# A change to a kernel

A Trainium2 kernel in raw Bass. Each change is traced through the code before it is run; then its result is given, and at the end why.

## The inputs

From the reference program:

~~~python
D_MODEL = 2048
BATCH = 1
SEQ = 256
DEPTH = 1
HEAD_DIM = 64
N_MIXERS = 4
GROUP_WIDTH = D_MODEL // N_MIXERS
N_HEADS = GROUP_WIDTH // HEAD_DIM
NSA_KV_HEADS = 2
NSA_GQA = N_HEADS // NSA_KV_HEADS
CMP_LEN = 32
CMP_STRIDE = 16
SLC_LEN = 64
SLC_TOP = 16
WINDOW = 512
FORCE_BONUS = 1.0e3
N_BUCKETS = 32
MAX_DISTANCE = 1024
CONV_W = 3
CHUNK = 128
Q_BLOCK = 128
D_FF = -(-8 * D_MODEL // (3 * 256)) * 256
NEG_INF = -1.0e30
A_Q_COLS = N_HEADS * HEAD_DIM
A_KV_COLS = 6 * NSA_KV_HEADS * HEAD_DIM
A_GATE_COLS = 3 * N_HEADS
B_COLS = 3 * GROUP_WIDTH
C_COLS = 2 * GROUP_WIDTH
D_COLS = 3 * GROUP_WIDTH
SPLIT_POINTS = (A_Q_COLS, A_Q_COLS + A_KV_COLS, A_Q_COLS + A_KV_COLS + A_GATE_COLS, A_Q_COLS + A_KV_COLS + A_GATE_COLS + B_COLS, A_Q_COLS + A_KV_COLS + A_GATE_COLS + B_COLS + C_COLS)
W_IN_COLS = SPLIT_POINTS[-1] + D_COLS
DEPTH_2 = 2
GRID_W = 64
N_MIXERS_2 = 2
BLOCK_Q = 128
ROPE_THETA = 10000.0
RMS_EPS = 1e-6
LN_EPS = 1e-5
A_HEADS = 16
A_KV_HEADS = 4
def setup_inputs(seed=0):
    out = dict(first_inputs(seed))
    for name, value in second_inputs(seed + 1).items():
        if name != "x":
            out[name + "_2"] = value
    return out
def setup_inputs(seed=0):
    import zlib
    import numpy as np
    out = dict(_drawn_inputs(seed))
    spreads = {}
    factors = {'q_gain': 4.786, 'k_gain': 4.59, 'attn_q_gain_2': 23.227, 'attn_k_gain_2': 25.2}
    for name, (base, spread) in spreads.items():
        noise = np.random.default_rng([zlib.crc32(name.encode()), seed]).standard_normal(out[name].shape)
        drawn = base * np.exp(spread * noise) if base else spread * noise
        out[name] = __import__('jax').numpy.asarray(drawn.astype(out[name].dtype))
    for name, factor in factors.items():
        out[name] = (out[name] * factor).astype(out[name].dtype)
    return out
~~~

## The kernel

This version passes the check below. Parts that the changes do not touch are left out, as marked.

~~~python
import math
from contextlib import ExitStack
import numpy as np
import concourse.bass as bass
from concourse import mybir
F32 = mybir.dt.float32
F32R = mybir.dt.float32r
ALU = mybir.AluOpType
ACT = mybir.ActivationFunctionType
AX = mybir.AxisListType.X
P = 128
T = 256
J = T // P
# ... lines 14 to 32 left out
AKV, AD = 4, 128
RH, RD, RV = 8, 256, 512
# ... lines 35 to 39 left out
ACROSS = 4 * 4 * 16
# ... lines 41 to 53 left out
PLAN = stream_plan()
def two_blocks(nc, A, out):
# ... lines 56 to 58 left out
    def at(name, off, shape, dt=F32):
        n = 4
        for s in shape[1:]:
            n *= s
        assert base + off + n <= limit, (name, off, n)
        return nc.alloc_sbuf_tensor_at(name, shape, dt, offset=base + off)
    KB = 1024
# ... lines 66 to 74 left out
    R0 = S0 + 2560 + 2560
# ... lines 76 to 135 left out
    kTa = at("kTa", E0, [P, J, AKV, P])
# ... lines 137 to 141 left out
    qTa = at("qTa", E0 + 36 * KB, [P, 2, J, 4, P])
    gA = at("gA", E0 + 44 * KB, [P, J, W])
    PA = at("PA", E0 + 48 * KB, [P, 2, J, T])
    PTa = [at("PTa0", R0 + 8 * KB, [P, 2, J, 2, P]), at("PTa1", E0 + 52 * KB, [P, 2, J, 2, P])]
    pS = [at("pS0", R0 + 12 * KB, [P, 2, W]), at("pS1", R0 + 28 * KB, [P, 2, W])]
    tS = at("tS", E0 + 68 * KB, [P, J, W])
    oaS = [at("oaS0", E0 + 24 * KB, [P, J, W]), at("oaS1", E0 + 28 * KB, [P, J, W])]
    oaT = [at("oaT0", E0 + 32 * KB, [P, J, 4, P]), at("oaT1", E0 + 24 * KB, [P, J, 4, P])]
    oA = at("oA", E0 + 56 * KB, [P, AKV, J, W])
    gn = at("gn", E0 + 72 * KB, [P, 4, P])
    X3 = at("X3", R0 + 32 * KB, [P, J, D])
    xr3 = at("xr3", R0 + 48 * KB, [P, 2, J, W])
    lnG = at("lnG", R0 + 56 * KB, [P, D])
    lnB = at("lnB", R0 + 64 * KB, [P, D])
    T2dH = at("T2dH", R0, [P, RH * 4, T], F32R)
    T2dL = at("T2dL", R0 + 32 * KB, [P, RH * 4, T], F32R)
# ... lines 158 to 164 stand in the diff
    rTL = at("rTL", G0 + 32 * KB, [P, J, 4, P], F32R)
    rTs = at("rTs", G0 + 32 * KB, [P, J, 4, P])
    oS = at("oS", R0 + 28 * KB, [P, J, W])
    oT = at("oT", R0 + 60 * KB, [P, J, 4, P])
    vH = at("vH", G0 + 36 * KB, [P, J, W], F32R)
    vL = at("vL", G0 + 20 * KB, [P, J, W], F32R)
    SM = at("SM", G0 + 24 * KB, [P, 2, T])
    SMH = at("SMH", G0 + 26 * KB, [P, 2, T], F32R)
    SML = at("SML", G0 + 40 * KB, [P, 2, T], F32R)
    oR = at("oR", G0 + 24 * KB, [P, J, W])
    gR = at("gR", G0 + 28 * KB, [P, J, W])
    X4 = at("X4", G0, [P, J, D])
    xr4 = at("xr4", G0 + 16 * KB, [P, 2, J, W])
    lnG2 = at("lnG2", G0 + 24 * KB, [P, D])
    lnB2 = at("lnB2", G0 + 32 * KB, [P, D])
    dpos = at("dpos", R0 + 16 * KB, [P, 2, T])
    dneg = at("dneg", R0 + 18 * KB, [P, 2, T])
    mt = at("mt", R0 + 20 * KB, [P, 2, 2 * T])
    lg = at("lg", R0 + 24 * KB, [P, 8, 2 * RH])
    whi2 = at("whi2", R0 + 72 * KB, [P, SPLITS, HALF, W], F32R)
    wlo2 = at("wlo2", R0 + 88 * KB, [P, SPLITS, HALF, W], F32R)
    whi3 = at("whi3", 64 * KB, [P, SPLITS, HALF, W], F32R)
    wlo3 = at("wlo3", 80 * KB, [P, SPLITS, HALF, W], F32R)
    used = [0]
# ... lines 189 to 214 left out
    def sem(name):
        return ctx.enter_context(nc.semaphore(name))
    landed = [sem(f"landed{n}") for n in range(RAWS)]
    hi_ready, lo_ready, mm_done = sem("hi_ready"), sem("lo_ready"), sem("mm_done")
    acc_out = [sem("acc_out0"), sem("acc_out1")]
    tb_full, tb_hi, tb_done = sem("tb_full"), sem("tb_hi"), sem("tb_done")
    act_c, dve_c, pool_c = sem("act_chain"), sem("dve_chain"), sem("pool_chain")
    ret_c, reta_c = sem("ret_chain"), sem("reta_chain")
    x_in = [sem(f"x_in{n}") for n in range(FB + 1)]
    w_first, x_act, x_dve, ssx_ps = sem("w_first"), sem("x_act"), sem("x_dve"), sem("ssx_ps")
    rest_in, par_in, w1_in = (sem(x) for x in ("rest_in", "par_in", "w1_in"))
    ms1, rs1 = sem("ms1"), sem("rs1")
    warm_set, w_second, q_hi, q_lo = (sem(x) for x in ("warm_set", "w_second", "q_hi", "q_lo"))
    bias_in = sem("bias_in")
    zd_ready, msk_in = sem("zd_ready"), sem("msk_in")
    nsa_ms, nsa_rs, nsa_qk, z_T, zz_ready = (sem(x) for x in ("nsa_ms", "nsa_rs", "nsa_qk", "z_T", "zz_ready"))
    qk_T, qkT_out, cmp1, hT_ready, cmp2 = (sem(x) for x in ("qk_T", "qkT_out", "cmp1", "hT_ready", "cmp2"))
    kcn_ready, kc_T, kcT_out = (sem(x) for x in ("kcn_ready", "kc_T", "kcT_out"))
    cs_full, cs_sub, cs_exp, pc_ready, pc_T, pcT_out = (
        sem(x) for x in ("cs_full", "cs_sub", "cs_exp", "pc_ready", "pc_T", "pcT_out"))
    gexp, s_full, s_max, s_exp, p_norm, p_T, pT_out, nsa_pv, nsa_o = (
        sem(x) for x in ("gexp", "s_full", "s_max", "s_exp", "p_norm", "p_T", "pT_out", "nsa_pv", "nsa_o"))
    d_T, dT_out, z_full, d_log, d_sp, d_arg, d_cap, d_a, d_pv, d_o = (
        sem(x) for x in ("d_T", "dT_out", "z_full", "d_log", "d_sp", "d_arg", "d_cap", "d_a", "d_pv", "d_o"))
    sg_in, sg_ready, cv_ms, cv_rs, cv_ready, sgu_full, oc_ready = (
        sem(x) for x in ("sg_in", "sg_ready", "cv_ms", "cv_rs", "cv_ready", "sgu_full", "oc_ready"))
    conv_c = sem("conv_chain")
    cw_in, ob_ready, gg_in, g_sq, g_ms, g_rs, mixed_ready = (
        sem(x) for x in ("cw_in", "ob_ready", "gg_in", "g_sq", "g_ms", "g_rs", "mixed_ready"))
    pad_ready = sem("pad_ready")
    sq_dve, sq_in, sq_hi = sem("sq_dve"), sem("sq_in"), sem("sq_hi")
    gF_in, xg2, x1_sq = (sem(x) for x in ("gF_in", "xg2", "x1_sq"))
    xr1_in, x1_st, xr3_in, xr4_in = ([sem(f"{x}{n}") for n in range(2)] for x in ("xr1_in", "x1_st", "xr3_in", "xr4_in"))
# ... lines 248 to 262 stand in the diff
            self.eng, self.s, self.n, self.base = eng, s, 0, 0
        def link(self, ins):
            ins.then_inc(self.s, 1)
            self.n += 1
            self.eng.wait_ge(self.s, self.base + self.n)
    def half_no(ph, c, hf, i):
        before, per = PLAN[ph][:2]
        q = 2 * (before + c) + hf
        return (q if isinstance(i, int) and i == 0 else i * (2 * per) + q), (2 * c + hf) % SPLITS
    def place(ph, c, hf, i):
        h, first = 2 * c + hf, isinstance(i, int) and i == 0
        if ph == "out2" and h >= 2 * PLAN[ph][1] - SPLITS:
# ... lines 275 to 280 left out
    def load(eng, ph, c, srcs, i=0):
        before, per, _, _, _ = PLAN[ph]
# ... lines 283 to 290 left out
    def land(eng, ph, c, i):
        _, _, start, body, incs = PLAN[ph]
        v = start[c % RAWS] + sum(incs[c % RAWS:c + 1:RAWS])
        eng.wait_ge(landed[c % RAWS], v if isinstance(i, int) and i == 0 else i * body[c % RAWS] + v)
    def split_hi(eng, ph, c, hf, n=W, i=0):
# ... lines 296 to 298 left out
        hi_, _, depth = place(ph, c, hf, i)
# ... lines 300 to 303 left out
    def split_lo(eng, ph, c, hf, n=W, i=0):
        q, s = half_no(ph, c, hf, i)
        hi_, lo, _ = place(ph, c, hf, i)
# ... lines 307 to 309 left out
    def products(eng, ph, c, hf, TH, TL, kt0, blk, n=W, first=False, last=False, i=0):
# ... lines 311 to 319 left out
        hi_, lo, _ = place(ph, c, hf, i)
# ... lines 321 to 329 left out
    def products_of(eng, j, ph, c, hf, TH, TL, kt0, blk, first=False, last=False, done=None):
# ... lines 331 to 333 left out
        hi_, lo, _ = place(ph, c, hf, 0)
# ... lines 335 to 344 left out
    def block_done(eng, ph, c, i=0):
        q, _ = half_no(ph, c, 1, i)
# ... lines 347 to 362 left out
    def group_across(eng, squares, turned, r, landed_):
        src = squares[r * 32:(r + 1) * 32, :].rearrange("p (x b t) -> p x b t", b=4, t=32)
        for b in range(4):
            dst = turned[b * 32:(b + 1) * 32, :].rearrange("p (x r t) -> p x r t", r=4, t=32)
            eng.dma_start(dst[:, :, r, :], src[:, :, b, :]).then_inc(landed_, 16)
    def line3(t):
        return t.rearrange("p a b -> p (a b)")
    def line4(t):
        return t.rearrange("p a b c -> p (a b c)")
    def line5(t):
        return t.rearrange("p a b c d -> p (a b c d)")
    def block_across(eng, n, squares, turned, r):
        if r == 0:
            eng.wait_ge(sq_dve, n * 3 + 2)
        group_across(eng, line3(squares), line4(turned), r, sq_in)
    def turned_hi(eng, n, dst, turned, blocks):
        eng.wait_ge(sq_in, blocks * ACROSS)
# ... lines 380 to 403 left out
    TB = {"mix": 0, "out1": 8, "down": 10, "in2": 12, "out2": 16, "ret": 24}
    def where1(c):
        return (c % 2, c // 2) if c < PAIRED else (c // 4, c % 4)
    def last1(b):
        return PAIRED - 2 + b if b < 2 else 4 * b + 3
    X_AT = {0: [("kt", n) for n in range(4)], 2: [("kt", n) for n in range(4, 8)], 5: [("sq", 0)],
            6: [("kt", n) for n in range(8, 12)], 7: [("sq", 1)], 8: [("sq", 2)], 9: [("kt", n) for n in range(12, 16)],
            11: [("sq", 3)]}
    X_DONE = {step: n + 1 for n, step in enumerate(step for p in sorted(X_AT) for step in X_AT[p])}
    BLOCKS2 = [("q", 0), ("k", 0), ("v", 0), ("q", 1), ("q", 2), ("q", 3), ("g", 0), ("g", 1), ("g", 2), ("g", 3)]
    COL2 = {"q": 0, "k": D, "v": D + W, "g": D + 2 * W}
    ROT = [(0, 11, "q", 0), (1, 19, "k", 0), (3, 35, "q", 1), (4, 43, "q", 2), (5, 51, "q", 3)]
# ... lines 416 to 422 stand in the diff
    NU = 2 * NH
    CONV = 66
    MIX = [(0, Aq), (1, Bb), (3, Dq), (2, Cu)]
    MIX_TR = [-4, -2, 0, 0, 2, 3, 4, 5]
    def mix_bank(n):
        return (6, 6, 6, 7, 6, 7, 6, 7)[n]
    def ubank(u):
        return bank[4 + u % 2]
    def zbank(k):
        return bank[4 + k % 3]
    def head_cols(h, j):
        return slice((2 * (h % 4) + j) * HD, (2 * (h % 4) + j + 1) * HD)
# ... lines 435 to 441 left out
    def _(sp):
# ... lines 443 to 447 left out
        sp.dma_start(xT[:, 0:HALF, :], A["x_t"][:, 0:HALF, :]).then_inc(x_in[0], 16)
        sp.dma_start(raw[:, 0, 0, :], first[:, 0, :]).then_inc(w_first, 16)
        sp.dma_start(xT[:, HALF:CK, :], A["x_t"][:, HALF:CK, :]).then_inc(x_in[1], 16)
        sp.dma_start(raw[:, 0, HALF:CK, :], first[:, HALF:CK, :]).then_inc(landed[0], 16)
        for c in range(1, 4 * NB1):
            b, cc = where1(c)
            col, n, _ = BLOCKS1[b]
            if c in (2, 4, 5):
                n_ = {2: 1, 4: 2, 5: 3}[c]
                ks = slice(CK * n_, CK * n_ + CK)
                sp.dma_start(xT[:, ks, :], A["x_t"][:, ks, :]).then_inc(x_in[n_ + 1], 16)
            load(sp, "in1", c, [(0, n, chunk(A["w_in"][0], cc, col, n))])
        for c in range(16):
            load(sp, "out1", c, [(0, W, chunk(A["w_out"][0], MIX[c % 4][0], c // 4 * W))])
        for c in range(8):
            w = A["w_ffn_gate"] if c < 4 else A["w_ffn_up"]
            load(sp, "ffn", c, [(0, W, chunk(w[0], c % 4, 0))])
        with sp.Fori(1, NF) as f:
            for c in range(8):
                w = A["w_ffn_gate"] if c < 4 else A["w_ffn_up"]
                load(sp, "ffn", c, [(0, W, dyn(w[0], c % 4, f * W))], f)
                if c >= 4:
                    block_across(sp, f + (SQ["ffn"] - 1), sg, avT, c - 4)
        for c in range(44):
            load(sp, "down", c, [(0, W, chunk(A["w_ffn_down"][0], c % 11, c // 11 * W))])
            if 4 <= c % 11 < 8:
                b = c // 11
                block_across(sp, SQ["down"] + b - 1, sg, avT, c % 11 - 4)
        def probs_across(k):
            sp.wait_ge(p_sq, 2 * k + 2)
            if k >= 2:
# ... lines 479 to 499 stand in the diff
                across2(4 * b + cc)
        for c in range(16):
            b, cc = OUT2[c]
            load(sp, "out2", c, [(0, W, chunk(A["attn_w_out_2"][0], cc, b * W))])
            across2(40 + c)
        def ret(i, first):
            for c in range(24):
                e, w, kc = c // 12, A["ret_w_in_2"][0], c % 4
                if c % 12 < 4:
                    load(sp, "ret", c, [(0, RD, dyn(w, kc, i * (2 * RD) + e * RD, RD)),
                                        (RD, 2 * RD, dyn(w, kc, i * (2 * RD) + (D + e * RD), RD))], i)
                else:
                    off = 2 * D + (0 if c % 12 < 8 else RH * RV) + e * RV
                    load(sp, "ret", c, [(0, W, dyn(w, kc, i * (2 * RV) + off))], i)
                if 6 <= c % 12 < 10 and (e or not first):
                    block_across(sp, i * 2 + (SQ["ret"] + e - 1), oS, oT, c % 12 - 6)
# ... lines 516 to 522 stand in the diff
        for c in range(32):
            load(sp, "out3", c, [(0, W, chunk(A["ret_w_out_2"][0], c % 8, c // 8 * W))])
        n = 0
        for j in range(J):
            for fb in range(FB):
                n += 1
                sp.wait_ge(x4_ready, n)
                cs = slice(fb * W, (fb + 1) * W)
                sp.dma_start(rows(out[0])[:, j, cs], X4[:, j, cs]).then_inc(out_st, 16)
        sp.wait_ge(out_st, 16 * n)
    @block.gpsimd
    def _(pool):
# ... lines 535 to 572 left out
        for b in range(FB):
# ... lines 574 to 580 left out
            if b < FB - 1:
                pool.wait_ge(sq_dve, 3 * (SQ["out1"] + b) + 2)
                for r in range(4):
                    group_across(pool, line3(sg), line4(avT), r, o_in)
        for n in range(2):
            pool.wait_ge(x1_st[n], 32)
        for b in range(FB):
# ... lines 588 to 591 left out
            if b == 1:
                for n, g in enumerate((A["attn_q_gain_2"], A["attn_k_gain_2"])):
                    pool.dma_start(gn[:, n, :], spread(g, P)).then_inc(tab_in, 16)
                    for q in range(4):
                        pool.dma_start(gn[:, 2 + n, 32 * q:32 * q + 32],
                                       bass.AP(g.tensor, 32 * (q ^ 1), [[0, P], [1, 32]])).then_inc(tab_in, 16)
            pool.dma_start(xr2[:, :, :], rows(scr_x1)[:, :, cs]).then_inc(xr2_in, 16)
            if b == FB - 1:
                pool.wait_ge(mm_done, 2 * PLAN["in2"][0])
                for n in range(2):
                    pool.dma_start(tabs[2 * n][:, :, :], A["rope_c"]).then_inc(tab_in, 16)
                    pool.dma_start(tabs[2 * n + 1][:, :, :], A["rope_s"]).then_inc(tab_in, 16)
# ... lines 604 to 617 stand in the diff
                for r in range(4):
                    group_across(pool, line3(oaS[g]), line4(oaT[g]), r, o_in)
        pool.wait_ge(tb_done, TB["out2"])
        for b in range(FB):
            if b == 2:
                pool.dma_start(lnG[:, :], spread(A["ln_gain_2"][0], D)).then_inc(ln_in, 16)
                pool.dma_start(lnB[:, :], spread(A["ln_bias_2"][0], D)).then_inc(ln_in, 16)
            if b >= 2:
# ... lines 626 to 647 stand in the diff
            pool.dma_start(xr4[:, b % 2, :, :], rows(scr_x3)[:, :, b * W:(b + 1) * W]).then_inc(xr4_in[b % 2], 16)
    @block.scalar
    def _(act):
        ch = Chain(act, act_c)
        def rstd(ms, ms_sem, n, done):
            act.wait_ge(ms_sem, n)
            ch.link(act.activation(ms, ms, ACT.Ln))
            act.activation(ms, ms, ACT.Exp, scale=-0.5).then_inc(done, 1)
        def table_exp():
            act.preload_act_table_set("natural_log_exp_and_others")
        def table_silu():
            act.preload_act_table(ACT.Silu)
# ... lines 660 to 672 left out
        def out1_block(b):
            _, n, dst = BLOCKS1[b]
# ... lines 675 to 803 left out
        for p in range(8 * NB1):
# ... lines 805 to 809 left out
            for what, n in X_AT.get(p, ()) if p else ():
                (x_hi_of if what == "kt" else x_square)(n)
# ... lines 812 to 824 left out
        def x1_hi(b):
            act.wait_ge(o_in, (b + 1) * ACROSS)
# ... lines 827 to 845 left out
        def ffn(f, first):
            for h in range(16):
# ... lines 848 to 862 left out
                if h == 11:
                    block_done(act, "ffn", 3, f)
                    if not first:
                        act.wait_ge(sq_in, f * ACROSS)
# ... lines 867 to 880 left out
        def exps(g, a):
            u = 4 * g + a
            act.wait_ge(a_max, u + 1)
            if u >= 2:
                act.wait_ge(p_sq, u - 1)
            if u >= 4:
                act.wait_ge(a_O, 2 * u - 6)
            for j in range(J):
                c = 2 * (u % 4) + j
                act.activation(PA[:, u % 2, j, :], bank[6][:, j * T:(j + 1) * T], ACT.Exp, bias=nmx[:, c:c + 1],
                               accum_out=nsum[:, c:c + 1]).then_inc(a_exp, 1)
        def in2_at(p):
# ... lines 893 to 895 left out
            for b, (kind, g) in enumerate(BLOCKS2):
                if p == 8 * b + 11:
                    B = BLK["in2"] + b
                    if kind == "g":
                        table_silu()
                    block_done(act, "in2", 4 * b + 3)
                    dst = {"q": xq, "k": xq, "v": vA, "g": gA}[kind]
                    n_rot = [r[0] for r in ROT]
                    if kind in "qk" and n_rot.index(b):
                        act.wait_ge(rot, 3 * n_rot.index(b) - 2)
                    if kind == "g" and g:
                        act.wait_ge(a_og, 2 * g)
                    for j in range(J):
                        act.activation(dst[:, j, :], ACC[B % 2][j], ACT.Silu if kind == "g" else ACT.Copy).then_inc(acc_out[B % 2], 1)
                    if kind == "g":
                        table_exp()
            for n, (b, e, kind, g) in enumerate(ROT):
                if p == e:
                    act.wait_ge(acc_out[(BLK["in2"] + b) % 2], 2 * ((BLK["in2"] + b) // 2) + 2)
                    if n:
                        act.wait_ge(rot, 3 * n - 2)
# ... lines 917 to 919 left out
            for g in range(AKV):
                for a in range(4):
                    if p == S_AT[g] + 3 * a + 3:
                        exps(g, a)
                if g < 2 and p == (72, 77)[g]:
                    act.wait_ge(o_in, (FB + g) * ACROSS)
# ... lines 926 to 967 left out
        def ret(i, rc_, first):
# ... lines 969 to 983 left out
            for h in range(48):
# ... lines 985 to 989 left out
                    rc_.link(act.activation(lg[:, 1, :], lg[:, 0, :], ACT.Exp, scale=-math.log(2.0)))
                    rc_.link(act.activation(lg[:, 2, :], lg[:, 1, :], ACT.Copy, scale=-1.0, bias=1.0))
                    act.activation(lg[:, 5, :], lg[:, 2, :], ACT.Ln).then_inc(lg1, 1)
                if first and h >= 16 and h % 4 == 0:
                    m = h // 4 - 4
                    act.wait_ge(mt_ready, m + 1)
                    act.activation(MM[:, m, :, :], mt[:, m % 2, :].rearrange("p (s t) -> p s t", s=2), ACT.Exp).then_inc(mm_ready, 1)
                if p == 11:
                    block_done(act, "ret", 12 * e + 3, i)
                    B = BLK["ret"] + 3 * e
                    if not first or e:
                        act.wait_ge(sq_dve, i * 6 + (3 * (SQ["ret"] + e - 1) + 2))
# ... lines 1002 to 1009 stand in the diff
                    block_done(act, "ret", 12 * e + 7, i)
                    B = BLK["ret"] + 3 * e + 1
                    if not first or e:
                        act.wait_ge(r_out, i * 2 + e)
                    for j in range(J):
                        act.activation(vH[:, j, :], ACC[B % 2][j], ACT.Copy).then_inc(r_vH, 1)
                if p == 20:
                    act.wait_ge(r_prod, i * 2 + (e + 1))
                    act.activation(SMH[:, :, :], SM[:, :, :], ACT.Copy).then_inc(r_SMH, 1)
                if h == 24 or (h == 0 and not first):
                    rstd_(brs, r_ms, i * 2 + e, r_rs)
                    table_silu()
# ... lines 1022 to 1038 left out
        for b in range(FB):
            for h in range(16):
                split_hi(act, "out3", 8 * b + h // 2, h % 2)
                if b == 0 and h == 0:
                    rstd(brs, r_ms, RH, r_rs)
# ... lines 1044 to 1058 left out
    def _(dve):
# ... lines 1060 to 1262 left out
        for b in range(NB1):
            for h in range(8):
# ... lines 1265 to 1269 left out
                for what, n in X_AT.get(p, ()) if p else ():
                    (x_lo_of if what == "kt" else x_sum)(n)
# ... lines 1272 to 1279 left out
        def x1_block(b):
# ... lines 1281 to 1291 left out
            if b < FB - 1:
                dve.wait_ge(xg2, b + 1)
                if b:
                    dve.wait_ge(o_in, b * ACROSS)
# ... lines 1296 to 1381 left out
        def max_of(u):
            dve.wait_ge(a_S, u + 1)
            c = 2 * (u % 4)
            dve.tensor_reduce(nmx[:, c:c + 2], bank[6].rearrange("p (j s) -> p j s", j=J), AX, MAX, negate=True).then_inc(a_max, 1)
        def probs_turned(u):
            dve.wait_ge(a_exp, 2 * u + 2)
            dve.transpose(pS[u // 2 % 2][:, u % 2, :], PA[:, u % 2, :, :].rearrange("p j s -> p (j s)")).then_inc(p_sq, 1)
        def head_out(u):
            g, a = u // 4, u % 4
            dve.wait_ge(a_PV, u + 1)
            if u == 0:
                dve.wait_ge(x2_st, 16 * FB)
            c = 2 * (u % 4)
# ... lines 1395 to 1400 stand in the diff
            if p == 3:
                for j in range(J):
                    tr_dve(dve, TB["down"] + j, part(T1H, 3, j), part(T1L, 3, j), k=j)
            if p == 7:
                dve.wait_ge(tab_in, 16 * 14)
                for n in range(4):
                    stt(tabs[n][:, :, :], tabs[n][:, :, :], AD ** -0.5 if n < 2 else 1.0, rep(gn[:, (0, 2, 1, 3)[n], :], 0, J),
                        MUL, MUL).then_inc(rot_c, 1)
            for n, (b, e, kind, g) in enumerate(ROT):
                C_, S_ = (tabs[2 * (kind == "k") + m][:, :, :] for m in range(2))
                if p == e + 1:
                    dve.wait_ge(q_sq, n + 1)
# ... lines 1413 to 1418 left out
                    dve.wait_ge(q_norm, n + 1)
                    if n == 0:
                        dve.wait_ge(rot_c, 4)
                    for j in range(J):
                        o, v = (a[:, j, :].rearrange("p (h n s d) -> p h n s d", h=4, s=2, d=32) for a in (tb, xq))
                        t = S_[:, j, :].rearrange("p (n s d) -> p n s d", s=2, d=32)
                        for s in range(2):
                            tt(o[:, :, :, s, :], v[:, :, :, 1 - s, :], rep(t[:, :, s, :], 0, 4), MUL).then_inc(rot_c, 1)
                    tt(ta[:, :, :].rearrange("p j (h d) -> p j h d", h=4), xq[:, :, :].rearrange("p j (h d) -> p j h d", h=4),
                       rep(C_, 1, 4), MUL).then_inc(rot_c, 1)
                if p == e + 4:
                    dve.wait_ge(rot_c, 4 + 5 * n + 5)
# ... lines 1431 to 1448 stand in the diff
                    for j in range(J):
                        tt(oA[:, g, j, :], oA[:, g, j, :], gA[:, j, :], MUL).then_inc(a_og, 1)
                if g < 2 and p == 61 + 8 * g:
                    for j in range(J):
                        dve.wait_ge(a_og, 2 * g + j + 1)
                        dve.transpose(oaS[g][:, j, :], oA[:, g, j, :]).then_inc(sq_dve, 1)
                if g < 2 and p == (73, 78)[g]:
                    cols_ = slice(4 * g, 4 * g + 4)
                    turned_lo(dve, SQ["in2"] + g, T2cH[:, cols_, :], T2cL[:, cols_, :], oaT[g])
                for j in range(J):
# ... lines 1459 to 1464 stand in the diff
            B = BLK[ph] + b
            block_done(dve, ph, c)
            dve.wait_ge(res_in[b % 2], 16 * (b // 2 + 1))
            for j in range(J):
                stt(dst[:, j, b * W:(b + 1) * W], res[:, b % 2, j, :], ALPHA, ACC[B % 2][j], MUL, ADD).then_inc(acc_out[B % 2], 1)
            dve.wait_ge(acc_out[B % 2], 2 * (B // 2) + 2)
            for j in range(J):
                c = 6 * (FB * j + b)
                ch.link(dve.bn_stats(bst[:, c:c + 6], dst[:, j, b * W:(b + 1) * W]))
        def ln_sum(L, j):
            ph, cpb, dst, res, res_in = LN[L][:5]
            B, b = BLK[ph] + FB - 1, FB - 1
# ... lines 1477 to 1495 left out
            Bv, ready = LN[L][6:]
            cs_ = slice(fb * W, (fb + 1) * W)
            d = LN[L][2][:, j, cs_]
            stt(d, d, brs[:, j:j + 1], Bv[:, cs_], MUL, ADD).then_inc(ready, 1)
        def ln_piece(L, fb, j):
            ln_center(L, fb, j)
            ln_finish(L, fb, j)
        def ln_affine(L, fb, j, scaled):
            G, Bv, ready = LN[L][5:]
            cs_ = slice(fb * W, (fb + 1) * W)
            d = LN[L][2][:, j, cs_]
            dve.wait_ge(ln_xn, SCALED[L] + scaled)
# ... lines 1508 to 1513 stand in the diff
                if p == (16, 19, 27)[b]:
                    ln_block("out2", X3, xr3, xr3_in, b, OUT2_LAST[b])
        def x3_lo(n):
            fb, j = X3_ORDER[n]
            tr_dve(dve, TB["out2"] + n, part(T1H, fb, j), part(T1L, fb, j), (4, 5, 6, 7), n)
        def x3_affine(n, scaled):
            fb, j = X3_ORDER[n]
            ln_affine(0, fb, j, scaled)
        def ret_lo(h):
            split_lo(dve, "ret", h // 2, h % 2)
        for h in range(SPLITS):
            ret_lo(h)
# ... lines 1526 to 1551 left out
        def ret(i, rc_, first):
            def stats(n):
                dve.wait_ge(r_out, n + 1)
# ... lines 1555 to 1566 left out
                stt(brs, brs, 1.0 / RV, dif, MUL, ADD).then_inc(r_ms, 1)
            def norm(n):
                dve.wait_ge(r_rs, n + 1)
                for j in range(J):
                    ts(oR[:, j, :], bank[(7, 5)[j]], bag[:, 2 * j:2 * j + 1], brs[:, j:j + 1], SUB, MUL).then_inc(r_norm, 1)
            def gate(n, e, k):
                B = BLK["ret"] + 3 * e + 2
                dve.wait_ge(r_norm, n * 2 + 2)
                v = 2 * (B // 2) + 2 + 6 * k
                dve.wait_ge(acc_out[B % 2], i * 6 + v if not isinstance(i, int) else 6 * i + v)
                for j in range(J):
                    tt(oR[:, j, :], oR[:, j, :], gR[:, j, :], MUL).then_inc(r_og, 1)
            def squares(n):
                for j in range(J):
                    dve.wait_ge(r_og, n * 2 + (j + 1))
# ... lines 1582 to 1586 left out
            for h in range(48):
# ... lines 1588 to 1598 left out
                    rc_.link(tt(d_, d_, y, MUL))
                    rc_.link(tt(l_, l_, d_, MUL))
                    rc_.link(tt(e_, e_, y, MUL))
                    rc_.link(tt(l_, l_, e_, SUB))
                if first and h >= 15 and h % 4 == 3 and h < 15 + 4 * RH:
                    m = (h - 15) // 4
                    if m >= 2:
                        dve.wait_ge(mm_ready, m - 1)
                    b_ = mt[:, m % 2, :]
                    rc_.link(ts(b_, dpos[:, :, :].rearrange("p s t -> p (s t)"), lg[:, 5, m:m + 1], None, MUL))
                    stt(b_, dneg[:, :, :].rearrange("p s t -> p (s t)"), lg[:, 5, RH + m:RH + m + 1], b_, MUL, ADD).then_inc(mt_ready, 1)
                if p == 12:
# ... lines 1611 to 1617 stand in the diff
                            ins.then_inc(rc_.s, 1)
# ... lines 1619 to 1624 stand in the diff
                        dve.transpose(rb[:, j, :], xr[:, j, :]).then_inc(r_sq, 1)
                if p == 18:
                    dve.wait_ge(r_hi, i * 4 + (2 * e + 1))
                    tt(rTL[:, :, 0:2, :], rTs[:, :, 0:2, :], rTH[:, :, 0:2, :].bitcast(F32), SUB).then_inc(r_TL, 1)
                    dve.wait_ge(r_hi, i * 4 + (2 * e + 2))
                    stt(rTL[:, :, 2:4, :], rTs[:, :, 2:4, :], RD ** -0.5, rTH[:, :, 2:4, :].bitcast(F32), MUL, SUB).then_inc(r_TL, 1)
                if p == 19:
                    B = BLK["ret"] + 3 * e + 1
                    for j in range(J):
                        dve.wait_ge(r_vH, i * 4 + (2 * e + j + 1))
                        tt(vL[:, j, :], ACC[B % 2][j], vH[:, j, :].bitcast(F32), SUB).then_inc(acc_out[B % 2], 1)
                if p == 21:
                    dve.wait_ge(r_SMH, hd + 1)
                    tt(SML[:, :, :], SM[:, :, :], SMH[:, :, :].bitcast(F32), SUB).then_inc(r_SM, 1)
                if p == 20:
                    dve.wait_ge(r_S, hd + 1)
# ... lines 1641 to 1643 left out
                    tt(SM[:, :, :], bank[6].rearrange("p (s t) -> p s t", s=2), M_, MUL).then_inc(r_prod, 1)
# ... lines 1645 to 1652 left out
                if first and h == 30:
                    dve.wait_ge(x3_st, 16)
# ... lines 1655 to 1677 left out
        for b in range(FB):
            for h in range(16):
                split_lo(dve, "out3", 8 * b + h // 2, h % 2)
                if b == 0 and h == 0:
                    dve.wait_ge(r_rs, RH)
                    for j in range(J):
                        ts(oR[:, j, :], bank[(7, 5)[j]], bag[:, 2 * j:2 * j + 1], brs[:, j:j + 1], SUB, MUL).then_inc(r_norm, 1)
                if b == 0 and h == 4:
                    B = BLK["out3"] - 1
                    dve.wait_ge(r_norm, 2 * RH)
                    dve.wait_ge(acc_out[B % 2], 2 * (B // 2) + 2)
                    for j in range(J):
                        tt(oR[:, j, :], oR[:, j, :], gR[:, j, :], MUL).then_inc(r_og, 1)
# ... lines 1691 to 1707 left out
    def _(pe):
# ... lines 1709 to 1733 left out
        def scores(u):
            h, kind = u // 2, u % 2
# ... lines 1736 to 1738 left out
            mm(o[:, 0:P], qZ[:, h, 0:P], kT[:, kind, 0:P], start=True, stop=True)
            mm(o[:, P:3 * P], qZ[:, h, P:T], kT[:, kind, :], start=True, stop=True).then_inc(s_full, 1)
# ... lines 1741 to 1747 left out
        def values(h):
# ... lines 1749 to 1752 left out
            for j in range(J):
                o = bank[7][:, head_cols(h, j)]
                mm(o, PcT[:, 2 * h + j, :], VRC[:, g, :], start=True, stop=False)
                for kind in range(2):
                    for s in range(j + 1):
                        n, v = j + s, (Akv[:, s, 6 * HD:8 * HD], Akw[:, s, 2 * HD:4 * HD])[kind]
                        m = mm(o, PT[:, h % 2, kind, n * P:(n + 1) * P], v[:, g * HD:(g + 1) * HD], start=False,
                               stop=kind == 1 and s == j)
# ... lines 1761 to 1789 left out
        def mix_at(p):
# ... lines 1791 to 1804 left out
            if p == 31:
# ... lines 1806 to 1809 left out
                for kind in range(2):
                    for j in range(J):
                        o = (2 * kind + j) * P
                        m = pe.transpose(bank[4][:, o:o + P], TK[:, kind, j, :], ident)
# ... lines 1814 to 1932 left out
            for j in range(J):
                tr_pe(pe, TB["down"] + j, x2b[:, j, :], k=j)
        for b in range(FB):
            for h in range(22):
                if b == 0 and h == 0:
                    pe.wait_ge(sq_dve, 3 * (SQ["down"] - 1))
                if b == 0 and h == 20:
                    pe.wait_ge(sq_dve, 3 * SQ["down"])
                products(pe, "down", 11 * b + h // 2, h % 2, T2bH, T2bL, 4 * (h // 2), BLK["down"] + b, W, h == 0, h == 21)
        def in2_at(p):
            for g in range(AKV):
                for a in range(4):
# ... lines 1945 to 1957 stand in the diff
                        if u == 0:
                            B = BLK["in2"] + 2
                            pe.wait_ge(acc_out[B % 2], 2 * (B // 2) + 2)
                        if u >= 2:
                            pe.wait_ge(a_O, 2 * u - 2)
                        for j in range(J):
                            for s in range(2):
                                m = mm(bank[(5, 7)[u % 2]][:, j * P:(j + 1) * P], PTa[u // 2 % 2][:, u % 2, j, s, :],
                                       vA[:, s, g * P:(g + 1) * P], start=s == 0, stop=s == 1)
                        m.then_inc(a_PV, 1)
                for j in range(J):
                    if g >= 2 and p == OT_AT[g][j]:
                        pe.wait_ge(a_og, 2 * g + 2)
# ... lines 1971 to 2028 left out
        def ret(i, first):
            for h in range(48):
# ... lines 2031 to 2035 left out
                if p == 18:
                    pe.wait_ge(r_TL, hd * 2 + 2)
# ... lines 2038 to 2043 left out
                    m.then_inc(r_S, 1)
                if p == 21:
                    pe.wait_ge(r_SM, hd + 1)
# ... lines 2047 to 2049 left out
                    for j in range(J):
                        for s in range(2):
# ... lines 2052 to 2054 left out
                            m = mm(o, SML[:, s, js], vH[:, s, :], start=False, stop=s == 1)
                    m.then_inc(r_out, 1)
# ... lines 2057 to 2059 left out
        for b in range(FB):
            for h in range(16):
# ... lines 2062 to 2068 left out
                if b == 0 and h == 5:
                    pe.wait_ge(r_og, 2 * RH)
# ... lines 2071 to 2095 left out
def constants():
# ... lines 2097 to 2105 left out
    before = (p[:, None] < p[None, :]).astype(f)
# ... lines 2107 to 2109 left out
    for name, hd in (("rope", AD), ("rope2", RD)):
# ... lines 2111 to 2116 left out
        for k, t in (("c", np.cos(ang)), ("s", np.sin(ang) * sign)):
            c[f"{name}_{k}"] = np.ascontiguousarray(t.astype(f).reshape(J, P, hd).transpose(1, 0, 2))
# ... lines 2119 to 2124 left out
def kernel(**inputs):
# ... lines 2126 to 2131 left out
    for name, a in {**given, **laid, **constants()}.items():
        arrays[f"in_{name}"] = a
        args[name] = nc.dram_tensor(f"in_{name}", a.shape, mybir.dt.from_np(a.dtype), kind="ExternalInput").ap()
    out = nc.dram_tensor("out_0", (1, T, D), F32, kind="ExternalOutput").ap()
# ... lines 2136 to 2138 left out
~~~

## The check

Each version is built for the chip and then run in the instruction-level simulator with its race detector on. The run must end, and the outputs must be finite and agree with the reference within bounds. A version can fail by a data race, a semaphore race, a deadlock, NaN or inf, wrong values, a read of memory that it has not written, or a refusal by the build. The simulator fills memory that was never written with NaN and refuses most reads of bytes that still belong to an earlier tile.

## Change 1, to the kernel above

~~~diff
--- before.py
+++ after.py
@@ -158,7 +158,7 @@
     G0 = R0 + 64 * KB
     MM = at("MM", G0, [P, RH, 2, T])
     rc = at("rc", G0 + 16 * KB, [P, J, RD])
-    rs_ = at("rs_", G0 + 18 * KB, [P, J, RD])
+    rs_ = at("rs_", R0 + 104 * KB, [P, J, RD])
     xr = at("xr", G0 + 24 * KB, [P, J, W])
     rb = at("rb", G0 + 28 * KB, [P, J, W])
     rTH = at("rTH", G0 + 28 * KB, [P, J, 4, P], F32R)
@@ -248,15 +248,15 @@
     xr2_in, x2_st = sem("xr2_in"), sem("x2_st")
     tab_in, rot_c, q_ms, q_rs, rot, t_in, q_sq, q_norm = (
         sem(x) for x in ("tab_in", "rot_chain", "q_ms", "q_rs", "rot", "t_in", "q_sq", "q_norm"))
-    a_S, a_max, a_exp, p_sq, p_in, p_in2, o_in, a_PV, a_O, a_og = (
-        sem(x) for x in ("a_S", "a_max", "a_exp", "p_sq", "p_in", "p_in2", "o_in", "a_PV", "a_O", "a_og"))
+    a_S, a_max, a_exp, p_sq, p_in, p_in2, t_in2, o_in, a_PV, a_O, a_og = (
+        sem(x) for x in ("a_S", "a_max", "a_exp", "p_sq", "p_in", "p_in2", "t_in2", "o_in", "a_PV", "a_O", "a_og"))
     ln_in, ln_ms, ln_rs, x3_ready, x3_st = (
         sem(x) for x in ("ln_in", "ln_ms", "ln_rs", "x3_ready", "x3_st"))
     acc_j0, ln_nm, ln_xn = sem("acc_j0"), sem("ln_nm"), sem("ln_xn")
-    rr_in = sem("rr_in")
+    rr_in, rc_in = sem("rr_in"), sem("rc_in")
     dist_in, lg1, mt_ready, mm_ready = (sem(x) for x in ("dist_in", "lg1", "mt_ready", "mm_ready"))
-    r_sq, r_in, r_in2, r_hi, r_S, r_SM, r_out, r_ms, r_rs, r_norm, r_og, r_TL, r_vH, r_prod, r_SMH = (
-        sem(x) for x in ("r_sq", "r_in", "r_in2", "r_hi", "r_S", "r_SM", "r_out", "r_ms", "r_rs", "r_norm", "r_og", "r_TL", "r_vH", "r_prod", "r_SMH"))
+    r_sq, r_hi, r_S, r_SM, r_out, r_ms, r_rs, r_norm, r_og, r_TL, r_vH, r_prod, r_SMH = (
+        sem(x) for x in ("r_sq", "r_hi", "r_S", "r_SM", "r_out", "r_ms", "r_rs", "r_norm", "r_og", "r_TL", "r_vH", "r_prod", "r_SMH"))
     x4_ready, out_st = sem("x4_ready"), sem("out_st")
     class Chain:
         def __init__(self, eng, s):
@@ -416,7 +416,10 @@
     S_AT = [28, 43, 55, 67]
     OT_AT = {2: (78, 80), 3: (85, 87)}
     PAIR = [s + 6 * h for s in S_AT for h in range(2)]
-    QK_AT = [(11, 11, 12, 12), (15, 15, 16, 16), (23, 23, 25, 25), (27, 29, 30, 30), (32, 33, 35, 36)]
+    PV_AT = [39, 45, 54, 60, 66, 72, 78, 83]
+    QK_AT = [11, 15, 23, 27, 32]
+    POOL2 = [("qk", 0), ("qk", 1), ("p", 0), ("qk", 2), ("p", 1), ("qk", 3), ("p", 2), ("p", 3), ("qk", 4), ("p", 4), ("o", 0),
+             ("p", 5), ("o", 1), ("p", 6), ("p", 7)]
     SW = [(0, P), (P, 3 * P)]
     U0 = 41
     Z0 = U0 + 22
@@ -479,21 +482,20 @@
                 sp.wait_ge(a_PV, 2 * k - 2)
             for r in range(2):
                 group_across(sp, line3(pS[k % 2][:, :, :]), line4(PTa[k % 2].rearrange("p u j s t -> p (u j) s t")), r, p_in)
-        def rotated_across(n, r):
+        def rotated_across(n):
             _, _, kind, g = ROT[n]
-            if r == 0:
-                sp.wait_ge(rot, 3 * n + 3)
-                if kind == "q" and g >= 2:
-                    sp.wait_ge(a_S, 4 * g - 4)
-            group_across(sp, line3(tS), line4(kTa) if kind == "k" else line4(qTa[:, g % 2, :, :, :]), r, t_in)
+            sp.wait_ge(rot, 3 * n + 3)
+            if kind == "q" and g >= 2:
+                sp.wait_ge(a_S, 4 * g - 4)
+            for r in range(2):
+                group_across(sp, line3(tS), line4(kTa) if kind == "k" else line4(qTa[:, g % 2, :, :, :]), r, t_in)
         def across2(c):
             for k in range(8):
                 if c == (PAIR[k] + 6) // 2 + 4:
                     probs_across(k)
             for n in range(len(ROT)):
-                for r in range(4):
-                    if c == QK_AT[n][r]:
-                        rotated_across(n, r)
+                if c == QK_AT[n]:
+                    rotated_across(n)
         for b, (kind, g) in enumerate(BLOCKS2):
             for cc in range(4):
                 load(sp, "in2", 4 * b + cc, [(0, W, chunk(A["attn_w_in_2"][0], cc, COL2[kind] + g * W))])
@@ -516,7 +518,7 @@
                 if c % 12 == 10:
                     sp.wait_ge(r_sq, i * 4 + (2 * e + 2))
                     for r in range(2):
-                        group_across(sp, line3(rb), line4(rTs), r, r_in)
+                        group_across(sp, line3(rb), line4(rTs), r, t_in)
         ret(0, True)
         with sp.Fori(1, RH // 2) as i:
             ret(i, False)
@@ -604,14 +606,22 @@
             pool.wait_ge(acc_out[(BLK["down"] + b) % 2], done)
             pool.dma_start(rows(scr_x2)[:, :, cs], x2b[:, :, :]).then_inc(x2_st, 16)
         pool.wait_ge(x2_st, 16 * FB)
-        for k in range(8):
-            pool.wait_ge(p_sq, 2 * k + 2)
-            if k >= 2:
-                pool.wait_ge(a_PV, 2 * k - 2)
-            for r in range(2, 4):
-                group_across(pool, line3(pS[k % 2][:, :, :]), line4(PTa[k % 2].rearrange("p u j s t -> p (u j) s t")), r, p_in2)
-            if k in (4, 5):
-                g = k - 4
+        for what, k in POOL2:
+            if what == "qk":
+                _, _, kind, g = ROT[k]
+                pool.wait_ge(rot, 3 * k + 3)
+                if kind == "q" and g >= 2:
+                    pool.wait_ge(a_S, 4 * g - 4)
+                for r in range(2, 4):
+                    group_across(pool, line3(tS), line4(kTa) if kind == "k" else line4(qTa[:, g % 2, :, :, :]), r, t_in2)
+            if what == "p":
+                pool.wait_ge(p_sq, 2 * k + 2)
+                if k >= 2:
+                    pool.wait_ge(a_PV, 2 * k - 2)
+                for r in range(2, 4):
+                    group_across(pool, line3(pS[k % 2][:, :, :]), line4(PTa[k % 2].rearrange("p u j s t -> p (u j) s t")), r, p_in2)
+            if what == "o":
+                g = k
                 pool.wait_ge(sq_dve, 3 * SQ["in2"] + 2 * g + 2)
                 if g:
                     pool.wait_ge(o_in, FB * ACROSS)
@@ -626,22 +636,22 @@
                 pool.wait_ge(acc_out[(BLK["out2"] + b) % 2], 2 * ((BLK["out2"] + b) // 2))
             pool.dma_start(xr3[:, b % 2, :, :], rows(scr_x2)[:, :, b * W:(b + 1) * W]).then_inc(xr3_in[b % 2], 16)
         pool.wait_ge(mm_done, 2 * PLAN["ret"][0])
+        pool.dma_start(rs_[:, :, :], A["rope2_s"]).then_inc(rr_in, 16)
         pool.dma_start(dpos[:, :, :], A["dist"][:, 0:2, :]).then_inc(dist_in, 16)
         pool.dma_start(dneg[:, :, :], A["dist"][:, 2:4, :]).then_inc(dist_in, 16)
         pool.dma_start(lg[:, 0, :], spread(A["ret_decay_exp_2"], 2 * RH)).then_inc(dist_in, 16)
         pool.wait_ge(x3_ready, FB * J)
         pool.wait_ge(mm_done, 2 * PLAN["ret"][0] + 2 * SPLITS)
-        pool.dma_start(rc[:, :, :], A["rope2_c"]).then_inc(rr_in, 16)
-        pool.dma_start(rs_[:, :, :], A["rope2_s"]).then_inc(rr_in, 16)
+        pool.dma_start(rc[:, :, :], A["rope2_c"]).then_inc(rc_in, 16)
         pool.dma_start(rows(scr_x3), X3[:, :, :]).then_inc(x3_st, 16)
-        pool.wait_ge(x3_st, 16)
         for hd in range(RH):
             pool.wait_ge(r_sq, 2 * hd + 2)
             for r in range(2, 4):
-                group_across(pool, line3(rb), line4(rTs), r, r_in2)
+                group_across(pool, line3(rb), line4(rTs), r, t_in2)
         pool.wait_ge(tb_done, TB["ret"] + 2)
         pool.dma_start(lnG2[:, :], spread(A["ln_gain_2"][1], D)).then_inc(ln_in, 16)
         pool.dma_start(lnB2[:, :], spread(A["ln_bias_2"][1], D)).then_inc(ln_in, 16)
+        pool.wait_ge(x3_st, 16)
         for b in range(FB):
             if b >= 2:
                 pool.wait_ge(acc_out[(BLK["out3"] + b) % 2], 2 * ((BLK["out3"] + b) // 2))
@@ -1002,8 +1012,8 @@
                     for j in range(J):
                         act.activation(xr[:, j, :], ACC[B % 2][j], ACT.Copy).then_inc(acc_out[B % 2], 1)
                 if p == 18:
-                    act.wait_ge(r_in, i * ACROSS + (e + 1) * (ACROSS // 2))
-                    act.wait_ge(r_in2, i * ACROSS + (e + 1) * (ACROSS // 2))
+                    act.wait_ge(t_in, i * ACROSS + (len(ROT) + e + 1) * (ACROSS // 2))
+                    act.wait_ge(t_in2, i * ACROSS + (len(ROT) + e + 1) * (ACROSS // 2))
                     act.activation(rTH[:, :, 0:2, :], rTs[:, :, 0:2, :], ACT.Copy).then_inc(r_hi, 1)
                     act.activation(rTH[:, :, 2:4, :], rTs[:, :, 2:4, :], ACT.Copy, scale=RD ** -0.5).then_inc(r_hi, 1)
                 if p == 19:
@@ -1395,6 +1405,11 @@
             ch.link(dve.reciprocal(nrw[:, c:c + 2], nsum[:, c:c + 2]))
             for j in range(J):
                 ts(oA[:, g, j, a * P:(a + 1) * P], bank[(5, 7)[u % 2]][:, j * P:(j + 1) * P], nrw[:, c + j:c + j + 1], None, MUL).then_inc(a_O, 1)
+        def in2_first(p):
+            for g in range(AKV):
+                for a in range(4):
+                    if p == S_AT[g] + 3 * a + 4:
+                        probs_turned(4 * g + a)
         def in2_at(p):
             if p == 0:
                 x2_block(FB - 1)
@@ -1431,18 +1446,17 @@
                     tt(ta[:, :, :], ta[:, :, :], tb[:, :, :], ADD).then_inc(rot, 1)
                     dve.wait_ge(rot, 3 * n + 1)
                     if n:
-                        dve.wait_ge(t_in, n * ACROSS)
+                        dve.wait_ge(t_in, n * (ACROSS // 2))
+                        dve.wait_ge(t_in2, n * (ACROSS // 2))
                     for j in range(J):
                         dve.transpose(tS[:, j, :], ta[:, j, :]).then_inc(rot, 1)
             for g in range(AKV):
                 for a in range(4):
                     if p == S_AT[g] + 3 * a + 3:
                         max_of(4 * g + a)
-                    if p == S_AT[g] + 3 * a + 4:
-                        probs_turned(4 * g + a)
-                    if p == S_AT[g] + 6 * (a // 2) + 12 + a % 2:
+                    if p == PV_AT[2 * g + a // 2] + 3 + a % 2:
                         head_out(4 * g + a)
-                if p == (60, 68, 76, 86)[g]:
+                if p == (60, 68, 76, 87)[g]:
                     B = BLK["in2"] + 6 + g
                     dve.wait_ge(acc_out[B % 2], 2 * (B // 2) + 2)
                     dve.wait_ge(a_O, 8 * g + 8)
@@ -1459,6 +1473,7 @@
                     if g >= 2 and p == OT_AT[g][j] + 3:
                         tr_dve(dve, TB["in2"] + 2 * (g - 2) + j, part(T2cH, g, j), part(T2cL, g, j), (4, 4), j)
         for p in range(80):
+            in2_first(p)
             split_lo(dve, "in2", p // 2, p % 2)
             in2_at(p)
         def ln_block(ph, dst, res, res_in, b, c):
@@ -1508,6 +1523,7 @@
             ch.link(tt(d, d, G[:, cs_], MUL))
             tt(d, d, Bv[:, cs_], ADD).then_inc(ready, 1)
         for p in range(32):
+            in2_first(80 + p)
             split_lo(dve, "out2", p // 2, p % 2)
             in2_at(80 + p)
             for b in range(FB - 1):
@@ -1611,7 +1627,7 @@
                     B = BLK["ret"] + 3 * e
                     v = 2 * (B // 2) + 2
                     dve.wait_ge(acc_out[B % 2], v if first else i * 6 + v)
-                    dve.wait_ge(rr_in, 32)
+                    dve.wait_ge(rr_in, 16)
                     for qk in range(2):
                         c_ = slice(qk * RD, (qk + 1) * RD)
                         for ins in swapped(dve, rb[:, :, c_], xr[:, :, c_], rs_[:, :, :], 64):
@@ -1619,6 +1635,7 @@
                     rc_.n += 4
                     dve.wait_ge(rc_.s, rc_.base + rc_.n)
                     xv = xr[:, :, :].rearrange("p j (k d) -> p j k d", k=2)
+                    dve.wait_ge(rc_in, 16)
                     rc_.link(tt(xv, xv, rep(rc[:, :, :], 1, 2), MUL))
                     rc_.link(tt(xr[:, :, :], xr[:, :, :], rb[:, :, :], ADD))
                     for j in range(J):
@@ -1945,13 +1962,14 @@
                     u = 4 * g + a
                     if p == S_AT[g] + 3 * a:
                         if a == 0:
-                            pe.wait_ge(t_in, (2 + g) * ACROSS)
+                            pe.wait_ge(t_in, (2 + g) * (ACROSS // 2))
+                            pe.wait_ge(t_in2, (2 + g) * (ACROSS // 2))
                         if u:
                             pe.wait_ge(a_exp, 2 * u)
                         for j in range(J):
                             m = mm(bank[6][:, j * T:(j + 1) * T], qTa[:, g % 2, j, a, :], kTa[:, :, g, :], start=True, stop=True)
                         m.then_inc(a_S, 1)
-                    if p == S_AT[g] + 6 * (a // 2) + 9 + a % 2:
+                    if p == PV_AT[u // 2]:
                         if a % 2 == 0:
                             pe.wait_ge(p_in, (u // 2 + 1) * (ACROSS // 2))
                             pe.wait_ge(p_in2, (u // 2 + 1) * (ACROSS // 2))
~~~

### Trace

1. Hunks in order.
- Layout: `rs_` moves from `G0 + 18 * KB` to `R0 + 104 * KB`, shape `[P, J, RD]`.
- Semaphores: `t_in2` and `rc_in` are added; `r_in` and `r_in2` are dropped.
- Schedule: `PV_AT` and `POOL2` are added; `QK_AT` becomes one index per rotation.
- SP: `rotated_across` moves groups r=0,1 only; the retention groups now raise `t_in`.
- Pool: it walks `POOL2`, moving r=2,3 of `tS`, of `pS`, and the `oaS` groups. `rs_` is loaded earlier on `rr_in`, `rc` on `rc_in`, and the `x3_st` wait moves down.
- ACT: the p==18 waits use `t_in` and `t_in2`.
- DVE: `in2_first` holds `probs_turned`; `tS` is guarded by two half counts; `head_out` and gate steps shift; `rr_in` 16, then `rc_in` 16.
- PE: the scores wait on half counts; both values of a pair sit at `PV_AT[u // 2]`.

2. New place of `rs_`. Its size is 2 * 256 * 4 = 2048 bytes per partition, so it spans R0+104 KB to R0+106 KB. `whi2` starts at R0+72 and `wlo2` at R0+88. That spacing gives 16 KB each if they abut, so `wlo2` would end at R0+104, just below `rs_`. Which other names reach R0+104? The line `G0 = R0 + 64 * KB` turns it into G0+40 KB. `vH` at G0+36 is 2 * 512 * 4 = 4 KB and ends at G0+40. `SML = at("SML", G0 + 40 * KB, [P, 2, T], F32R)` is 2 * 256 * 4 = 2048 bytes and spans G0+40 to G0+42. That is exactly R0+104 to R0+106: `rs_` and `SML` are the same bytes. The old place, G0+18 to G0+20, lay between the end of `rc` at G0+18 and `vL` at G0+20.

3. Does the overlap matter in time? `rs_` is written once by Pool: `pool.dma_start(rs_[:, :, :], A["rope2_s"]).then_inc(rr_in, 16)`, before the head loop. DVE reads it at p == 12 of each head in `swapped(dve, rb[:, :, c_], xr[:, :, c_], rs_[:, :, :], 64)`. The wait there is `dve.wait_ge(rr_in, 16)`, a level that holds for ever after the one load. The loop `for h in range(48)` covers two heads per `ret`, with p running within a head; the `e` indices and `h == 24` agree with that.

4. By hand, with hd the head number.
- Head 0, p 12: `rs_` holds the sine table, so the rotation is right.
- Head 0, p 21: after `r_SMH` reaches 1, `tt(SML[:, :, :], SM[:, :, :], SMH[:, :, :].bitcast(F32), SUB).then_inc(r_SM, 1)` writes all 2048 bytes, over the sine table.
- Head 1, p 12 (h = 36): `rr_in` is still 16 and the read returns head 0's `SM - SMH`.
- Head 4 reads head 3's remainders, and head 7 reads head 6's. No printed line reloads the table.

5. Is this a race rather than a plain overwrite? ACT at p == 11 waits on `sq_dve` for the preceding head before refilling `xr`, and DVE at p == 12 waits on `acc_out` from ACT. The previous head's `sq_dve` comes from `squares`, which needs `r_og`. The chain back through `r_norm` and `r_rs` reaches `stats`, with its `dve.wait_ge(r_out, n + 1)`, and PE raises `r_out` only after `pe.wait_ge(r_SM, hd + 1)`. So the `SML` write has completed before the next `rs_` read. In the other direction, the p 12 read is followed by `dve.wait_ge(rc_.s, ...)` before p 21. The accesses are ordered, so no race report follows from this overlap.

6. Size of the error. `SML` is what is left after rounding to the high part, so it is finite and tiny beside `SM`. The swapped term of the rotation then nearly vanishes, leaving x * cos for q and k of heads 1 to 7. Scores at positions with large angles change by order one. The per-head normalisation (`SUB, MUL` with `brs`) does not undo a change in which rows contribute. Seven of eight heads feed `out3` with wrong vectors.

7. Does the builder refuse the overlap? `at` asserts only the limit, and passing names already alias: `rb` and `rTH` both stand at G0+28 KB. `SML` already reached G0+42 KB, so the limit holds.

8. Counts on `t_in`. One `group_across` issues 4 DMAs of 16, which is 64, and ACROSS is 256; two groups make 128 = ACROSS // 2. Five rotations give 640 on each of `t_in` and `t_in2`. Retention head 0 waits for (5+0+1) * 128 = 768, head 1 for 896, head 2 (i = 1, e = 0) for 256 + 768 = 1024. The last, i = 3 and e = 1, waits for 768 + 896 = 1664 = 13 * 128. These agree. Scores wait for (2+g) * 128, which is k plus q groups 0 to g.

9. Can `POOL2` block? Rotations are turned in about step e+4: 15, 23, 39, 47, 55 (some lines are left out). `probs_turned` completes pairs at 35, 41, 50, 56, 62, 68, 74, 80. The list follows that order, apart from p3 ahead of qk4. For p3 Pool needs `p_sq` 8, at DVE step 56, and `a_PV` 4, at PE step 45. DVE at step 55 needs only `t_in2` 4 * 128, which qk3 has raised earlier in the list, so no cycle. qk4 then needs `a_S` 8, from PE step 52. o0 follows p4 (62) with its transposes at 61; o1 follows p5 (68) with 69.

10. PE values at `PV_AT` and reuse. Pair 7 at 83 needs `head_out(13)`, at 78 + 4 = 82. ACT `exps(8)` at 58 needs `head_out(4)`, at 57, and `exps(12)` at 70 needs `head_out(8)`, at 69. These run forward. At `OT_AT[3][0]` = 85 PE waits for `a_og` 8, raised by DVE at 87. DVE must pass the split of step 87 first, whose slot depends on products at 87 - SPLITS. SPLITS is in left-out lines; the 16 KB spacing of `whi2` suits a value of 4, with step 83 already behind PE. No closed cycle shows.

11. Early loads and the moved wait. `rc` has its own `rc_in` wait ahead of the multiply. `x3_st` still has `dve.wait_ge(x3_st, 16)` at h == 30, and Pool's wait precedes the `scr_x3` reads. The Trainium skill's DMA page says only the full completion count shows that data landed; each load here has such a wait.

12. Weighing. The other rearrangements hold as far as the printed lines show. The overlap of `rs_` with `SML` is certain on every schedule: it is an ordered overwrite of the sine table by head 0, read by heads 1 to 7. The forecast is a run that ends with finite outputs off the reference beyond the bounds.

Verdict before the run: it gives wrong values (chance of passing: 3 in 100).

### Result

The version failed with a semaphore race.

~~~text
SemaphoreRace: Pool (I-1444) increments semaphore 221:p_in2 from 128 to 144 and is not ordered after PE (I-10817)'s wait for it >= 128, which can be met by Pool (I-1426) (incremented it to 16), Pool (I-1427) (incremented it to 32), Pool (I-1428) (incremented it to 48), Pool (I-1429) (incremented it to 64), Pool (I-1430) (incremented it to 80), Pool (I-1431) (incremented it to 96), Pool (I-1432) (incremented it to 112), Pool (I-1433) (incremented it to 128) and also by Pool (I-1427) (incremented it to 32), Pool (I-1428) (incremented it to 48), Pool (I-1429) (incremented it to 64), Pool (I-1430) (incremented it to 80), Pool (I-1431) (incremented it to 96), Pool (I-1432) (incremented it to 112), Pool (I-1433) (incremented it to 128) and this update: on hardware the wait may pass after either.
~~~

## Trying a fix

Pool's pair 1 raises `p_in2` from 128 to 144, unordered with PE's pair 0 wait for 128. Pair 1 needs only `p_sq` 4, hence the scores of u = 3 at PE step 28+9 = 37. Formerly PE waited earlier within step 37; `PV_AT` moves that wait to 39. Pairs 3 to 7 slip likewise: scores 52, 58, 64, 70, 76 against waits 54, 60, 66, 72, 78. `p_in` on SP has the same pattern. Each pair must follow either that wait or its counted increments. Waiting on the issuer for 128 * k supplies the latter and keeps `PV_AT`. Separately, steps 2 to 4 found `rs_` over `SML`; `SML` can take G0+18 KB, vacated by `rs_`, while the early load stays.

~~~diff
--- before.py
+++ after.py
@@ -171,5 +171,5 @@
     SM = at("SM", G0 + 24 * KB, [P, 2, T])
     SMH = at("SMH", G0 + 26 * KB, [P, 2, T], F32R)
-    SML = at("SML", G0 + 40 * KB, [P, 2, T], F32R)
+    SML = at("SML", G0 + 18 * KB, [P, 2, T], F32R)
     oR = at("oR", G0 + 24 * KB, [P, J, W])
     gR = at("gR", G0 + 28 * KB, [P, J, W])
@@ -479,4 +479,6 @@
         def probs_across(k):
             sp.wait_ge(p_sq, 2 * k + 2)
+            if k:
+                sp.wait_ge(p_in, k * (ACROSS // 2))
             if k >= 2:
                 sp.wait_ge(a_PV, 2 * k - 2)
@@ -617,4 +619,6 @@
             if what == "p":
                 pool.wait_ge(p_sq, 2 * k + 2)
+                if k:
+                    pool.wait_ge(p_in2, k * (ACROSS // 2))
                 if k >= 2:
                     pool.wait_ge(a_PV, 2 * k - 2)
~~~

Each pair's increments now follow all 128 * k counted ones. The added waits depend only on DMAs already issued, so they close no cycle. `SML` spans G0+18 to G0+20 KB, between `rc` and `vL`. Its first write follows PE step 18, likely past the weights in `whi2`; its last read precedes the `xr4` load, as for `vL`. The sine table then survives. Remaining risk lies in left-out users of R0+104 KB and in races hidden behind the first report. Chance of passing: 80 in 100.

The patched version failed with a data race.

~~~text
RaceCondition: Single-core race (core 0)
WRITE(T2cH_112) without proper synchronization with prior op READ(PTa0_126) which is PE instruction #6015, but this WRITE is only synchronized with PE instructions through #6014.
Prior Instruction I-11464 :  PE Matmult wait:S[a_O]>=22 out=[dt.float32@bank5_set:[[512, 128], [1, 128]]] in=[dt.float32@vA_115_set+384:[[1024, 128], [1, 128]], dt.float32@PTa0_126_set:[[1024, 128], [1, 128]]] start_tensor_calc=True stop_tensor_calc=False tile_size=(128, 128) tile_position=(0, 0) 
Current Instruction I-3113 : ACT Activation wait:S[tb_full]>=13 out=[dt.float32r@T2cH_112_set+2048:[[4096, 128], [256, 4], [1, 128]]] in=[dt.float32@bank4_set:[[512, 128], [1, 512]], 0, 1, 0] func=ActivationFunctionType.Copy  update:S[tb_hi]++1
~~~

### A second try, on top of the first

The semaphore race is gone; its report had hidden this data race. `T2cH` element 2048 is 8 KB in; the named conflict with `PTa0` at R0+8 KB puts `T2cH` at R0, with g = 2's columns over `PTa0`. PE's matmul waits for `a_O` 22 = 2u-2, so u = 12, pair 6. `PV_AT[6]` is 78, and `OT_AT[2][0]` is 78 too. Within that step g = 2's transposes precede g = 3's values, so `tb_full` 13 says nothing of the `PTa0` read. Pair 6's first values formerly stood at 76. The values must precede the transposes. Step 77 for pair 6 supplies that, lies between old and new steps, and moves no transpose that left-out ACT lines may follow. Pair 7 at 83 already precedes 85.

~~~diff
--- before.py
+++ after.py
@@ -417,5 +417,5 @@
     OT_AT = {2: (78, 80), 3: (85, 87)}
     PAIR = [s + 6 * h for s in S_AT for h in range(2)]
-    PV_AT = [39, 45, 54, 60, 66, 72, 78, 83]
+    PV_AT = [39, 45, 54, 60, 66, 72, 77, 83]
     QK_AT = [11, 15, 23, 27, 32]
     POOL2 = [("qk", 0), ("qk", 1), ("p", 0), ("qk", 2), ("p", 1), ("qk", 3), ("p", 2), ("p", 3), ("qk", 4), ("p", 4), ("o", 0),
~~~

PE now issues both pair 6 products at 77, before the transposes at 78, so `tb_full` 13 follows every `PTa0` read. The pair needs `p_sq` 14 from DVE step 74 and `a_O` 24 from step 76, both reachable while PE stands at 77. `head_out` moves with `PV_AT` to 80 and 81, still ahead of the gate at 87. The risk is a later race, or a value fault in the retention part, not reached before this report. Chance of passing: 82 in 100.

The patched version passed the check.

The run confirms the last patch: the check passes, though the patched version was not run on a chip. Together the two patches cure both reported races. They give up starting a pair's transfers while the preceding pair's are in flight, and put one pair's value step at 77 instead of 78. The second try's placing of `T2cH` "at R0" was inferred, since the line that places it is left out; the message proves only an overlap. Neither the `p_in` wait nor the `SML` move was tested alone.

## Why change 1 failed

The rule is in the first message and in the Trainium skill's page on DMA: two DMAs in flight on one semaphore may let a wait pass early, and stale bytes were seen on trn2. An increment that the wait did not count is safe behind the wait or behind the counted increments. The score-to-turn chain gave the first kind of order before the change. A run on a chip could give wrong values, since `PTa` could be read before it is complete.

For aliased bytes, the count that frees a writer must come after the last read; the old value steps 76 and 77 put it there.

The trace in hindsight. Step 9 fell short: it asked of `POOL2` only "Can `POOL2` block?", and step 10 asked much the same of `PV_AT`. Step 8 counted `t_in` and `t_in2`, and no step asked what keeps one pair's increments behind PE's wait for the preceding pair. `a_PV` 2k - 2 proves only that pair k - 2 is done.

Step 10 also looked at `OT_AT[3][0]` only for a cycle, and did not compare pair 6 with `OT_AT[2]`. Both `PV_AT[6]` and `OT_AT[2][0]` were 78, and the loop over g settled which came first. That the buffers share bytes rests on left-out lines; the second message shows it.

The overlap of `rs_` and `SML` in steps 2 to 6 stands by the printed offsets: both begin at G0 + 40 KB. Its effect was not run, because races came first. The patched version no longer has it, as `SML` moves to G0 + 18 KB and ends at `vL`. Step 12 ranked this later fault first, though the in2 phase precedes retention. Its sentence that the other rearrangements hold as far as the printed lines show is false, since the printed steps show the gap on `p_in2`.

To carry over. When a change delays a wait on a semaphore that successive DMA batches share, or issues the next batch earlier, check that the next batch's issue still follows either that wait or a wait for the previous batch's full count. When it delays a read or brings forward a write to aliased bytes, check also that the writer still waits for a signal that comes after the last read.
